# A change to a kernel

A Trainium2 kernel in Tile. Each change is traced through the code before it is run; then its result is given, and at the end why.

## The inputs

From the reference program:

~~~python
D_MODEL = 1024
BATCH = 1
SEQ = 2048
DEPTH = 1
DEC_BATCH = 8
DEC_SEQ = 4
PAST_LEN = 16384
PAGE_SIZE = 128
MIX_WIDTH = D_MODEL
SSM_WIDTH = MIX_WIDTH // 2
SSM_GROUP = 16
SSM_GROUPS = SSM_WIDTH // SSM_GROUP
SSM_STATE = 64
RET_WIDTH = MIX_WIDTH - SSM_WIDTH
RET_HEADS = 4
RET_HEAD_DIM = RET_WIDTH // RET_HEADS
RET_CHUNK = 128
ROPE_BASE = 10000.0
MEM_LEN = 256
MEM_HEADS = 4
MEM_HEAD_DIM = D_MODEL // MEM_HEADS
D_FF = 4 * D_MODEL
PROJ_WIDTH = SSM_WIDTH + 4 * RET_WIDTH
EPS = 1e-6
DT_MIN = 1e-3
DT_MAX = 1e-1
kernel_name = "hymba_s5_retnet_memxattn_step"
F32 = jnp.float32
~~~

The reference program's inputs, by name, type and shape:

~~~text
x_prompt: float32 [1, 2048, 1024]
x_sample: float32 [8, 4, 1024]
mem_prompt: float32 [1, 256, 1024]
state_s5_re: float32 [1, 8, 32, 64]
state_s5_im: float32 [1, 8, 32, 64]
state_ret: float32 [1, 8, 4, 128, 128]
cache_mem_k: float32 [1, 8, 256, 4, 256]
cache_mem_v: float32 [1, 8, 256, 4, 256]
g_mix: float32 [1, 1024]
w_in: float32 [1, 1024, 2560]
lam_re: float32 [1, 32, 64]
lam_im: float32 [1, 32, 64]
log_dt: float32 [1, 32]
b_re: float32 [1, 32, 64, 16]
b_im: float32 [1, 32, 64, 16]
c_re: float32 [1, 32, 16, 64]
c_im: float32 [1, 32, 16, 64]
d_skip: float32 [1, 512]
w_glu: float32 [1, 512, 512]
ret_gn: float32 [1, 512]
w_out: float32 [1, 1024, 1024]
g_xattn: float32 [1, 1024]
g_mem: float32 [1, 1024]
w_mq: float32 [1, 1024, 1024]
w_mk: float32 [1, 1024, 1024]
w_mv: float32 [1, 1024, 1024]
w_mo: float32 [1, 1024, 1024]
g_mlp: float32 [1, 1024]
w_up: float32 [1, 1024, 4096]
w_down: float32 [1, 4096, 1024]
g_final: float32 [1024]
~~~

## The kernel

This version passes the check below. Parts that the changes do not touch are left out, as marked.

~~~python
from collections import deque
from contextlib import ExitStack
import numpy as np
import concourse.bass as bass
import concourse.tile as tile
from concourse import mybir
from concourse._compat import with_exitstack
F32 = mybir.dt.float32
F32R = mybir.dt.float32r
I32 = mybir.dt.int32
AF = mybir.ActivationFunctionType
ALU = mybir.AluOpType
PSUM = bass.MemoryType.PSUM
DRAM = bass.MemoryType.DRAM
P = 128
D = 1024
# ... lines 17 to 20 left out
BT = 512
NBLK = SEQ // BT
SB = 1
TM_ = BT + NS
KT = D // P
HEADS = 4
# ... lines 27 to 36 left out
HQ = TM_ // 2
JOBS = ("A11", "A12", "S2", "S1", "S3", "S4", "A22")
GAMMA = [1.0 - 2.0 ** (-5.0 - h) for h in range(HEADS)]
SET = {"e_v": 0, "e_v1": 2, "e_u": 1, "e_u1": 1, "e_q": 2, "e_q0": 1, "e_k": 1, "e_k0": 0, "e_g": 2, "e_g0": 1,
# ... lines 41 to 44 left out
    "x_qm": 1, "x_pm": 2, "x_qs": 2, "x_vm": 1, "x_p1": 0, "x_p2": 0, "x_t1": 2, "x_t2": 2, "x_t3": 1, "x_sq": 2,
    "x_rq": 1, "x_sr": 2, "lo": 0, "l_mk": 0, "l_mv": 0, "l_wq": 0, "l_wo": 0, "l_q": 0, "l_k": 0, "l_g": 1,
    "l_o": 0, "l_o1": 5, "l_mo": 2, "l_mo1": 1, "l_up": 5, "l_dn": 0, "l_s0": 0, "l_s1": 2, "l_s2": 0, "l_s3": 4,
    "l_gl": 0, "n_cl": 21, "n_fa": 2, "n_u": 4, "n_g": 4, "ml1": 2350, "ml2": -1050, "ld1": -1150, "sc1": -550,
    "sb1": 300, "sb2": 650, "sb3": 200, "sb4": 700, "sb5": -350, "sb7": 150, "sb8": 400, "sg1": 350, "sg2": 300,
    "sw1": 500, "re2": 300, "re3": 400, "re4": -600, "re5": 550, "rs2": 950, "rs3": 100, "rs4": -550, "rs5": 200,
    "lc1": 3100, "kv1": 7400, "at0": -1000, "at1": 0, "at2": 1200, "at3": -1500, "at5": 2050, "sk1": 1700,
# ... lines 52 to 58 stand in the diff
        self.raw = self.hl = self.lo = self.again = self.into = None
        self.tag = tag
        self.keep = False
class Side:
    def __init__(self, gen, wake):
        self.gen, self.wake, self.last, self.done = gen, wake, 0.0, False
class Model:
    RATE = {"V": (65.0, 1.042), "A": (80.0, 0.834), "G": (140.0, 2.11)}
    def __init__(self):
        self.free = dict(V=0.0, A=0.0, G=0.0, SP=0.0, DMA=0.0)
        self.bufs, self.rings, self.last, self.table = {}, {}, 0.0, None
    def name(self, tile, ring, bufs):
        self.bufs[tile.name] = dict(w={}, r={}, prev=None, ring=(self.rings.setdefault(ring, []), bufs))
        return tile
    def where(self, ap):
        dims = [tuple(d) for d in ap.ap]
        p0 = p1 = 0
        lo = ap.offset
        if ap.space != DRAM:
            row, n = dims.pop(0)
            if row:
                p0, lo = divmod(lo, row)
            p1 = p0 + n
        dims = sorted((abs(s), n) for s, n in dims if n > 1)
        w = 1 + sum((n - 1) * s for s, n in dims[:-1])
        s, n = dims[-1] if dims else (1, 1)
        return p0, p1, lo, lo + (n - 1) * s + w, s, w
    @staticmethod
    def meet(x, y):
        if x[1] and (x[1] <= y[0] or y[1] <= x[0]) or x[3] <= y[2] or y[3] <= x[2]:
            return False
        if x[4] == y[4] and x[5] <= x[4] and y[5] <= y[4]:
            d = (y[2] - x[2]) % x[4]
            return d < x[5] or x[4] - d < y[5]
        return True
    def buf(self, ap):
        d = self.bufs.setdefault(ap.name, dict(w={}, r={}, prev=None, ring=None))
        if d["ring"] is not None:
            ring, bufs = d["ring"]
            d["prev"] = ring[-bufs] if len(ring) >= bufs else None
            ring.append(ap.name)
            d["ring"] = None
        return d
    @staticmethod
    def lag(a, b):
        if a == "DMA":
            return 950.0
        if b == "DMA":
            return 1200.0
        if "PE" in (a, b):
            return 0.0 if a == b else 210.0
        return 90.0 if a == "G" else 140.0
    def after(self, eng, outs, ins, look=False):
        t = 0.0
        for ap in ins:
            x = self.where(ap)
            for y, (u, e) in self.buf(ap)["w"].items():
                if u > t - 1000.0 and self.meet(x, y):
                    t = max(t, u + self.lag(e, eng))
        for ap in outs:
            x, d = self.where(ap), self.buf(ap)
            for k in "wr":
                for y, (u, e) in d[k].items():
                    if e != eng and u > t - 1000.0 and self.meet(x, y):
                        t = max(t, u + self.lag(e, eng))
            p = self.bufs.get(d["prev"])
            if p is not None:
                for k in "wr":
                    for u, e in p[k].values():
                        if e != eng:
                            t = max(t, u + self.lag(e, eng))
                if not look:
                    d["prev"] = None
        return t
    def note(self, eng, outs, ins, end):
        for k, aps in (("w", outs), ("r", ins)):
            for ap in aps:
                self.buf(ap)[k][self.where(ap)] = (end, eng)
    def ready(self, *aps):
        return max((u + self.lag(e, "V") for ap in aps for u, e in self.buf(ap)["w"].values()), default=0.0)
    def done(self, eng, name, outs, ins, func=None):
# ... lines 140 to 142 left out
        if name == "dma_start":
            t = self.free["SP"] = max(self.free["SP"] + 60.0, self.after("DMA", outs, ins) - 1200.0)
            t = max(t + 1200.0, self.free["DMA"])
            end = t + 91.0 + 4.0 * n * outs[0].shape[0] / 360.0
            self.free["DMA"] = end
# ... lines 148 to 150 left out
        end = max(self.free[eng], self.after(eng, outs, ins)) + c + r * n
# ... lines 152 to 154 left out
        self.free[eng] = end
        self.last = max(self.last, end)
        self.note(eng, outs, ins, end)
class Engine:
    def __init__(self, model, eng, key):
        self.model, self.eng, self.key = model, eng, key
    def __getattr__(self, name):
        f = getattr(self.eng, name)
        def call(*args, **kw):
            outs = [x for x in ([kw["out"]] if "out" in kw else list(args[:1])) + [kw.get("accum_out")] if x is not None]
            ins = [x for x in list(args[0 if "out" in kw else 1:]) + [v for k, v in kw.items() if k not in ("out", "accum_out")]
                   if isinstance(x, bass.AP)]
            self.model.done(self.key, name, outs, ins, args[2] if name == "activation" else None)
            return f(*args, **kw)
        return call
class Either:
    def __init__(self, model, engines, key):
        self.model, self.engines, self.key = model, engines, key
    def __getattr__(self, name):
        def call(*args, **kw):
            i = SET[self.key]
            if i == 2:
                out = kw["out"] if "out" in kw else args[0]
                ins = [x for x in list(args[1:]) + [kw.get("in0"), kw.get("in1")] if isinstance(x, bass.AP)]
                n = int(np.prod(out.shape[1:]))
                when = []
                for e in self.engines:
                    c, r = Model.RATE[e.key]
                    when.append(max(self.model.free[e.key], self.model.after(e.key, [out], ins, True)) + c + r * n)
                i = int(when[1] < when[0])
            return getattr(self.engines[i], name)(*args, **kw)
        return call
class Pool:
    def __init__(self, model, pool, name):
        self.model, self.pool, self.key = model, pool, name
    def tile(self, shape, dt, tag, name, bufs=1):
        return self.model.name(self.pool.tile(shape, dt, tag=tag, name=name, bufs=bufs), (self.key, tag), bufs)
class Order:
    def __init__(self, model, load, split):
        self.clock, self.sides, self.model, self.load, self.split = 0.0, [], model, load, split
        self.far = 2
    def spawn(self, gen, *aps):
        s = Side(gen, max(self.clock, self.model.ready(*aps)))
        self.sides.append(s)
        return s
    def resume(self, s):
        last, self.model.last = self.model.last, 0.0
        try:
            x = next(s.gen)
            s.last = self.model.last + (SET[x] if isinstance(x, str) else 200)
            if x is None or isinstance(x, str):
                s.wake = max(self.clock, s.last)
            elif isinstance(x, list):
                s.wake = max(self.clock, self.model.ready(*x))
            else:
                s.wake = max(s.wake, self.clock) + x
        except StopIteration:
            s.done = True
            self.sides.remove(s)
        self.model.last = max(last, self.model.last)
    def work(self, out, ins, cost):
        self.clock = max(self.clock, self.model.after("PE", [out], ins)) + cost
        self.model.note("PE", [out], ins, self.clock)
    def poll(self):
        while True:
            due = [s for s in self.sides if s.wake <= self.clock]
            if not due:
                return
            self.resume(min(due, key=lambda s: s.wake))
    def join(self, s):
        self.until(lambda: s.done)
    def until(self, cond):
        while not cond():
            self.resume(min(self.sides, key=lambda x: x.wake))
    def finish(self, todo):
        for u in todo:
            if u.lo is not None:
                u.lo()
                u.lo = None
    def run(self, main):
        todo, end = deque(), False
        while True:
            while not end and sum(i.src is not None for i in todo) < AHEAD + self.far:
                i = next(main, None)
                if i is None:
                    end = True
                    break
                todo.append(i)
            if not todo:
                break
            units = [i for i in todo if i.src is not None]
            it = todo.popleft()
            if it.src is not None:
                for n, u in enumerate(units[:AHEAD + self.far]):
                    if u.raw is None:
                        u.raw = self.load(u.src, u.into)
                    if n <= AHEAD - it.tight and u.hl is None:
                        u.hl, u.lo = (self.keep if u.keep else self.split)(u.raw, u.eng)
                    if n == 0 and u.lo is not None:
                        u.lo()
                        u.lo = None
                for n, _ in enumerate(it.fn(it.hl)):
                    self.poll()
                    if n == SET[it.tag]:
                        self.finish(todo)
                self.finish(todo)
            elif it.again is not None:
                for _ in it.fn(it.again.hl):
                    self.poll()
            elif it.side is not None:
                self.join(it.side())
            elif it.cond is not None:
# ... lines 267 to 270 left out
        while self.sides:
            self.join(self.sides[0])
@with_exitstack
def tile_decoder_step(ctx: ExitStack, tc: tile.TileContext, ins: dict, outs: dict):
    nc = tc.nc
    model = Model()
    V, A, G, SY = (Engine(model, e, k) for e, k in ((nc.vector, "V"), (nc.scalar, "A"), (nc.gpsimd, "G"), (nc.sync, "SP")))
    T = nc.tensor
    def E(key):
        return Either(model, (V, G), key)
    def lasting(name, **kw):
        return Pool(model, ctx.enter_context(tc.tile_pool(name=name, bufs=1, **kw)), name)
    const, wpool, dram, com, psum = (lasting("const"), lasting("wpool"), lasting("dram", space=DRAM), lasting("com"),
                                     lasting("psum", space=PSUM))
# ... lines 285 to 287 left out
    A.activation(warm, ones, AF.Square)
# ... lines 289 to 291 left out
    def ctile(name, shape, now=False):
# ... lines 293 to 295 left out
        else:
            late.append((t, name))
# ... lines 298 to 312 left out
    V.tensor_scalar(gnh, ret_gn, 0.5, None, op0=ALU.mult)
# ... lines 314 to 316 left out
    cat_d = dram.tile([KT, P, NTOK], F32, tag="cat_d", name="cat_d")
# ... lines 318 to 327 left out
    def dense(name="dn"):
        return psum.tile([P, 512], F32, tag="dn", name=name, bufs=4)
    def aux(name="ax"):
        return psum.tile([P, 512], F32, tag="ra", name=name, bufs=2)
    side, held = ["sa"], {"zps": False}
# ... lines 333 to 335 left out
    def xin():
        return com.tile([P, TM_], F32, tag="x", name="x", bufs=3)
    def act():
        return com.tile([P, 2, TM_], F32R, tag="act", name="act", bufs=NA)
    def zact():
        return com.tile([P, 2, TM_], F32R, tag="z", name="z", bufs=4)
    def load_unit(src, into=None):
        raw = into() if into else wpool.tile([P, 1024], F32, tag="raw", name="raw", bufs=3)
# ... lines 344 to 351 left out
    def split_unit(raw, eng, pool=None, tag="whl", bufs=NW):
# ... lines 353 to 362 left out
    od = Order(model, load_unit, split_unit)
# ... lines 364 to 392 left out
        V.tensor_tensor(out=t, in0=y, in1=y, op=ALU.mult)
        V.scalar_tensor_tensor(out=t, in0=t, scalar=-0.1875, in1=x, op0=ALU.mult, op1=ALU.mult)
        V.scalar_tensor_tensor(out=y, in0=t, scalar=0.5625, in1=y, op0=ALU.add, op1=ALU.mult)
        V.tensor_tensor(out=t, in0=y, in1=y, op=ALU.mult)
        V.scalar_tensor_tensor(out=t, in0=t, scalar=1.0 / 0.140625, in1=x, op0=ALU.mult, op1=ALU.mult)
        V.scalar_tensor_tensor(out=t, in0=t, scalar=-10.0 / 3.0, in1=t, op0=ALU.add, op1=ALU.mult)
        V.scalar_tensor_tensor(out=y, in0=t, scalar=5.0, in1=y, op0=ALU.add, op1=ALU.mult)
# ... lines 400 to 432 left out
    def spread(dst, rs, t, last=None, row=None):
        nt = min(t, BT) // P
        b = aux("sp")
        if row is not None:
            W = [8, 4, P]
# ... lines 438 to 456 left out
    def s5_setup(sp):
# ... lines 458 to 477 left out
        mul, add, sub = ALU.mult, ALU.add, ALU.subtract
# ... lines 479 to 525 left out
        bufs = []
# ... lines 527 to 603 left out
        tt(a, b_, add, out=a)
# ... lines 605 to 706 left out
    def all_tables(jt, fhf, fl, hpi):
        W = [P, 4, 129]
        jb = jt.unsqueeze(1).to_broadcast(W)
        for b in range(4):
            by = lambda f: f[:, 4 * b:4 * b + 4].unsqueeze(2).to_broadcast(W)
# ... lines 712 to 742 left out
    def pt(name, shape, tag, bufs=1, dt=F32):
        return pool[name].tile(list(shape), dt, tag=tag, name=tag, bufs=bufs)
    def call(f):
        return Item(f)
# ... lines 747 to 869 left out
        return com.tile(list(shape), F32, tag=f"xr{i % NX}", name=name)
    def shared_acc():
        return com.tile([P, TM_], F32, tag="acc", name="acc")
    def mk(shape, tag, bufs=1, dt=F32):
# ... lines 874 to 877 left out
    def mb(shape, tag, bufs=1, dt=F32):
# ... lines 879 to 889 left out
    def mix_take(B, k, x, rest=None):
# ... lines 891 to 902 left out
        else:
            sq = mk((P, TM_), "tmp", 3)
# ... lines 905 to 921 left out
    def mix_scale(B):
        t, c0, acc = B["t"], B["c0"], B["acc"]
# ... lines 924 to 943 left out
            raw = wpool.tile([P, 1024], F32, tag="raw", name="raw", bufs=3)
# ... lines 945 to 1069 left out
    def s5_chain(B):
# ... lines 1071 to 1098 left out
        if B["sample"]:
# ... lines 1100 to 1103 left out
            W = [NS, 4, 4, 32]
# ... lines 1105 to 1108 left out
                    V.tensor_tensor(out=ue, in0=B["us"][:, 4 * be:4 * be + 4].unsqueeze(2).to_broadcast(W),
                                    in1=stm.unsqueeze(1).unsqueeze(3).to_broadcast(W), op=ALU.mult)
# ... lines 1111 to 1119 left out
        for be in range(4):
# ... lines 1121 to 1137 left out
        V.tensor_tensor(out=A_, in0=vr, in1=co1, op=ALU.mult)
        V.tensor_tensor(out=B_, in0=vi, in1=si1, op=ALU.mult)
        E("x_s1").tensor_tensor(out=A_, in0=A_, in1=B_, op=ALU.add)
        V.tensor_tensor(out=C_, in0=vr, in1=si1, op=ALU.mult)
        yield "sb1"
        V.tensor_tensor(out=B_, in0=vi, in1=co1, op=ALU.mult)
# ... lines 1144 to 1171 left out
        py = aux2("py")
# ... lines 1173 to 1228 left out
        A.activation(gl, y, AF.Square, scale=4.0)
# ... lines 1230 to 1232 left out
        A.activation(gl, gl, AF.Tanh, scale=4.0 * 0.7978845608028654)
        yield "sg2"
        V.scalar_tensor_tensor(out=gl, in0=gl, scalar=1.0, in1=y, op0=ALU.add, op1=ALU.mult)
# ... lines 1236 to 1282 left out
    def retention(B, h, H, last):
        while any(not s.done for s in last):
# ... lines 1285 to 1297 left out
        V.tensor_tensor(out=scs, in0=psc.rearrange("p (a b) -> p a b", a=4),
                        in1=rmask[:, h, :].unsqueeze(1).to_broadcast([P, 4, P]), op=ALU.mult)
# ... lines 1300 to 1304 left out
        prev = [S[h]] + [Sv[:, c, :] for c in range(3)]
# ... lines 1306 to 1315 left out
        V.scalar_tensor_tensor(out=S[h], in0=prev[3], scalar=gc, in1=pkv[:, cs[3]], op0=ALU.mult, op1=ALU.add)
# ... lines 1317 to 1338 left out
        V.scalar_tensor_tensor(out=sg[:, :BT], in0=pt_, scalar=gnh[:, h:h + 1], in1=gate[:, :BT],
                               op0=ALU.mult, op1=ALU.mult)
# ... lines 1341 to 1411 left out
    def glu_items(B):
        t, c0 = B["t"], B["c0"]
        yield Item(None, side=lambda: B["s5"])
        for u in range(2):
            def done(oo, out, u=u):
# ... lines 1417 to 1422 left out
                th = mk((P, TM_), "tmp", 3)
# ... lines 1424 to 1431 left out
        yield call(lambda: B.__setitem__("glu", True))
    def mixer_items():
        yield opener("mixa")
        yield call(mix_init)
        yield opener("s5s")
        first = list(proj_v(blk[0]))
        def start():
            M["set"] = od.spawn(s5_setup(pool["s5s"]))
            blk[0]["ld"] = od.spawn(first_load(blk[0], first, M["set"]))
            od.resume(blk[0]["ld"])
            blk[0]["ld"].wake = 1e18
        yield call(start)
        for B in blk:
            nxt = blk[B["b"] + 1] if B["b"] + 1 < NBLK else None
            yield from first if B["b"] == 0 else proj_v(B)
            n, m = (HEADS, HEADS) if nxt is not None else (SET["n_u"], SET["n_g"])
            for h in range(HEADS + 1):
                if h == m and B["b"]:
                    yield from glu_items(blk[B["b"] - 1])
                if nxt is None and h >= HEADS - 2:
                    def early(h=h):
                        if h == HEADS - 2:
                            M["ld"] = od.spawn(mem_load())
                        od.resume(M["ld"])
                    yield call(early)
                if h == n:
                    if nxt is not None:
                        yield call(lambda N=nxt: mix_begin(N))
# ... lines 1460 to 1462 left out
            if B["b"] == 0:
# ... lines 1464 to 1466 left out
                yield call(lambda: blk[0].__setitem__("s5", od.spawn(s5_chain(blk[0]), blk[0]["uT"])))
        yield Item(None, side=lambda: rets[-1])
# ... lines 1469 to 1472 left out
        for n, it in enumerate(mem_items()):
            if n > 6 and n % 5 < 2:
                it.into = lambda n=n: more(n % 5)
            if n == 7:
                yield call(lambda: setattr(od, "far", 2 + SET["n_fa"]))
            if n == 28:
                yield call(lambda: setattr(od, "far", 2))
            if n == SET["n_cl"]:
                M["hold"] = True
                yield call(lambda: blk[0].__setitem__("cl", od.spawn(cat_load(blk[0]))))
            yield it
            if n == 27:
                yield call(lambda: M.pop("hold"))
        yield from out_items(blk[0])
        yield call(lambda: od.spawn(late_chain(blk[0])))
        yield from glu_items(blk[-1])
        def finish():
            while od.sides:
                od.join(od.sides[0])
            SY.dma_start(outs["s5s"], blk[SB]["hn"])
# ... lines 1493 to 1496 left out
        yield call(finish)
        yield closer("mixb")
        yield closer("mixa")
    def rk(shape, tag, bufs=1, dt=F32):
        return pt("rest", shape, tag, bufs, dt)
    def actl():
        return rk((P, 2, TM_), "actl", NL, F32R)
    def squares(B, o, t, lo=0):
        x, c = B["x"][o], slice(lo, t)
        if o == 0:
            if lo == 0:
                B["acc"] = shared_acc()
            A.activation(B["acc"][:, c], x[:, c], AF.Square)
        elif lo:
            if o > 1:
                V.tensor_tensor(out=B["acc"][:, c], in0=B["acc"][:, c], in1=B["sq"][:, c], op=ALU.add)
            B["sq"] = rk((P, TM_), "relu", 2)
            A.activation(B["sq"][:, c], x[:, c], AF.Square)
        else:
            sq = rk((P, TM_), "relu", 2) if "rest" in pool else xin()
            A.activation(sq[:, c], x[:, c], AF.Square)
            (V if "tail" in B else E("x_rq")).tensor_tensor(out=B["acc"][:, c], in0=B["acc"][:, c], in1=sq[:, c], op=ALU.add)
    def rest_stats(B, tag, t):
        cols = tok_cols(B["acc"], t)
        if t > BT:
            cols.append((B["acc"][:, BT:t], NS))
        return stats(pool["rest"], B["acc"], cols, tag)
# ... lines 1524 to 1526 left out
    def normed_split(B, o, gain, hs, t):
        hs[o] = a = act() if o < KT - 4 or "rest" not in pool else zact()
# ... lines 1529 to 1531 left out
    def normed(B, o, gain, hs, t):
        B["lo"].append(normed_split(B, o, gain, hs, t))
        squares(B, o, t)
# ... lines 1535 to 1538 left out
    def cat_load(B):
        t, c0 = B["t"], B["c0"]
        B["cats"], cs = [], []
        def dma():
            ci = xin()
            SY.dma_start(ci[:, :t], cat_d[len(cs), :, c0:c0 + t])
            cs.append(ci)
        dma()
        dma()
        for k in range(KT):
            if k == NA - 4 and B["b"] == 0:
# ... lines 1550 to 1555 stand in the diff
            split(a[:, :, :t], cs[k][:, :t])
            B["cats"].append(a)
    def x_load(B, ks):
        for k in ks:
            x = wide(KT * B["b"] + k, (P, TM_), "x")
            SY.dma_start(x[:, :B["t"]], ins["xT"][k, :, B["c0"]:B["c0"] + B["t"]])
            B.setdefault("x", []).append(x)
    def late_norm(B, n=KT):
# ... lines 1564 to 1567 left out
        for j in B["late"][:n]:
            squares(B, j, B["t"])
        del B["late"][:n]
    def late_chain(B):
        while B["late"]:
            late_norm(B, 1)
            yield "lc1"
    def out_items(B):
        B["hs"] = [None] * KT
        B["late"] = late = []
        B["lo"] = []
        yield Item(None, side=lambda: B["cl"])
        if B["b"] == 0:
            yield call(lambda: x_load(B, range(KT)))
        for o in range(KT):
            def done(_, out, o=o):
# ... lines 1584 to 1587 left out
                if B["sample"]:
                    if o == 0:
                        M["xs"] = rk((P, KT, NS), "xs")
                    G.tensor_copy(M["xs"][:, o], B["x"][o][:, BT:TM_])
                if B["more"]:
                    G.tensor_copy(B["x"][o][:, BT:TM_], M["xs"][:, o])
                if o < 2 or KT - 4 <= o < KT - 1 and B["b"] > 0:
                    normed(B, o, g_xat, B["hs"], B["t"])
                else:
                    late.insert(0, o) if o == KT - 1 and B["b"] > 0 else late.append(o)
                if o == KT - 1 and B["b"] > 0:
                    late_norm(B)
            yield fm_item(ins["w_out"][o], one, lambda: B["cats"], B["t"], done, eng=ve("e_o1" if o % 2 else "e_o"), tag="l_o1" if o % 2 else "l_o")
    def score_items(B, h):
        keep = []
        def hold(hl):
            keep.append(hl.rearrange("p s (k m) -> p s k m", k=4))
            yield
        def both(hl):
            ws = keep + [hl.rearrange("p s (k m) -> p s k m", k=4)]
            ks = (0, 1, 4, 5, 6, 7, 2, 3)
            for pair in range(2):
# ... lines 1610 to 1616 left out
                for n, (k, j) in enumerate(order):
                    t = 2 * pair + j
                    for i, (a, b) in enumerate(PASSES):
                        mm(out[j], B["hs"][k][:, a, t * P:(t + 1) * P], ws[k // 4][:, b, k % 4, :],
# ... lines 1621 to 1623 left out
                od.spawn(softmax(B, h, pair, out), *out)
# ... lines 1625 to 1628 left out
    def softmax(B, h, pair, out):
        while "sc" not in B:
            yield 200
        sc, pr = B["sc"], slice(2 * pair, 2 * pair + 2)
        if pair == 0:
            while h and B.get("ad", 0) < h:
                yield 200
            B["p", h] = rk((P, 4, MEM), "p")
            B["pm", h] = [rk((P, 4), x) for x in ("mx", "nb", "sm")]
# ... lines 1638 to 1641 left out
        V.scalar_tensor_tensor(out=nb[:, pr], in0=mx[:, pr], scalar=-1.0, in1=sc[:, pr],
                               op0=ALU.mult, op1=ALU.mult)
# ... lines 1644 to 1656 left out
        for m in range(2):
# ... lines 1658 to 1662 left out
            res.append(a)
# ... lines 1664 to 1666 left out
    def att_scale(B):
        yield SET["at0"]
        rs = rest_stats(B, "nx", B["t"])
        B["sc"] = sc = rk((P, 4), "sc")
        V.tensor_scalar(sc, rs[:, :4], 1.0 / 16.0, None, op0=ALU.mult)
        if B["sample"]:
            M["ssc"] = rk((NS, 1), "ssc")
            V.tensor_scalar(M["ssc"], rs[:NS, 4:5], 1.0 / 16.0, None, op0=ALU.mult)
    def sample_keep(B):
        M["hss"] = t = rk((P, 2, NB, 2, NS), "pmk", 1, F32R)[:, 0]
        for k in range(KT):
            G.tensor_copy(t[:, k], B["hs"][k][:, :, BT:TM_].bitcast(F32))
# ... lines 1679 to 1730 left out
        V.tensor_tensor(out=s1, in0=ps[:NS], in1=s1, op=ALU.add)
# ... lines 1732 to 1740 left out
        V.tensor_tensor(out=q[:, :, :, 1], in0=src, in1=q[:, :, :, 0].bitcast(F32), op=ALU.subtract)
# ... lines 1742 to 1747 left out
        V.tensor_tensor(out=x, in0=pp.rearrange("p (o c) -> p o c", o=4), in1=x, op=ALU.add)
# ... lines 1749 to 1764 left out
        V.tensor_tensor(out=s1, in0=ss[:NS], in1=s1, op=ALU.add)
        mx, sm = rk((NS, 1), "smx"), rk((NS, 1), "ssm")
        V.tensor_reduce(mx, s1, axis=mybir.AxisListType.X, op=ALU.max)
        V.tensor_scalar(mx, mx, sc, -1.0, op0=ALU.mult, op1=ALU.mult)
        A.activation(s1, s1, AF.Exp, bias=mx, scale=sc, accum_out=sm)
        V.reciprocal(sm, sm)
        V.tensor_scalar(s1, s1, sm, None, op0=ALU.mult)
# ... lines 1772 to 1789 left out
        V.tensor_tensor(out=o1, in0=ps[:NS], in1=o1, op=ALU.add)
# ... lines 1791 to 1796 left out
        V.tensor_tensor(out=o[:, :, 1], in0=src, in1=o[:, :, 0].bitcast(F32), op=ALU.subtract)
# ... lines 1798 to 1810 left out
    def mo_last(B, u, ahead):
# ... lines 1812 to 1815 left out
        def both(hl):
            ws = {HEADS - 2: keep, HEADS - 1: several(hl, 4, 2)}
# ... lines 1818 to 1836 left out
    def attention_items(B):
# ... lines 1838 to 1857 left out
        last = [list(mo_last(B, u, ahead)) for u in range(2)]
        for u in range(2):
            yield from last[u]
    def mlp_items(B, nxt):
# ... lines 1862 to 1864 left out
        def mlp_scale():
            yield SET["ms0"]
            rs = rest_stats(B, "nm", t)
            yield "ms1"
            rb = rk((P, TM_), "rb")
            yield from spread(rb, rs, t, 4, rk((P, TM_), "sq"))
# ... lines 1871 to 1873 left out
        def up_items(g):
            a_of[g] = res = []
            for m in range(4):
                def done(_, out):
                    def ev():
                        a = actl()
                        r, r2 = rk((P, TM_), "relu", 2), rk((P, TM_), "sq")
# ... lines 1881 to 1883 left out
                        A.activation(a[:, 0, :t], r[:, :t], AF.Square)
# ... lines 1885 to 1887 left out
                        res.append(a)
                    ev() if "mrb" in B else pend.append(ev)
                yield fm_item(ins["w_up"][4 * g + m], one, lambda: B["hm"], t, done, eng=ve("e_up1" if m % 2 else "e_up"), tag="l_up")
        def down_items(g):
            parts = [(0, BT // 2), (BT // 2, BT)] if g == 7 and B["last"] else [(0, t)]
            kept = {}
            for lo, hi in parts:
                for u in range(4):
                    def done(oo, out, u=u, lo=lo, hi=hi):
                        o = 2 * u + oo
                        add_to(B["x"][o], out)
                        if g == 7:
                            squares(B, o, hi, lo)
# ... lines 1901 to 1909 left out
                if g == 7:
                    def fin(lo=lo, hi=hi):
                        if lo:
                            od.join(B["fin"])
                        B["fin"] = od.spawn(final(B, lo, hi), B["acc"])
                    yield call(fin)
        def hidden(g, c):
            h, ops = t // 2, a_of[g]
            b11, b12, b21, b22 = (c[:, :, i, :h] for i in range(4))
            def sub(out, a, b):
                for k in range(2):
                    G.tensor_tensor(out=out[:, k], in0=a[:, k], in1=b[:, k], op=ALU.subtract)
            def keep(name, src):
                before = divmod(7 * g + JOBS.index(name) - NL, 7)
                while g and B["prog"] < 14 * before[0] + 8 + before[1]:
# ... lines 1925 to 1929 left out
                for k in range(2):
                    G.tensor_tensor(out=a[:, k, 1, :h], in0=src[:, k], in1=a[:, k, 0, :h].bitcast(F32), op=ALU.subtract)
                ops[name] = a
                yield SET["q_h"]
            yield [c]
            t2 = rk((P, 2, HQ), "t2")[:, :, :h]
            yield from keep("A11", b11)
            sub(b11, b12, b11)
            sub(t2, b22, b11)
            yield from keep("A12", b21)
            sub(b21, b21, t2)
            yield from keep("S2", t2)
            sub(b12, b22, b12)
# ... lines 1943 to 1946 left out
        def up_seven(g):
            a_of[g] = {}
            c_of = {}
            for m in range(4):
                def done(_, out, m=m):
                    def ev():
                        if m == 0:
                            c_of[0] = rk((P, 2, 4, HQ), "hc")
                        c = c_of[0]
                        r = rk((P, TM_), "relu", 2)
# ... lines 1957 to 1960 left out
                        for i in range(2):
                            G.tensor_tensor(out=c[:, m // 2, 2 * (m % 2) + i, :t // 2], in0=v[:, i], in1=v[:, i], op=ALU.mult)
                        if m == 3:
                            hid[g] = od.spawn(hidden(g, c))
                    if m == 0 and g:
                        while not hid[g - 1].done:
                            od.resume(hid[g - 1])
                    ev() if "mrb" in B else pend.append(ev)
                yield fm_item(ins["w_up"][4 * g + m], one, lambda: B["hm"], t, done, eng="v2", tag="l_up")
        def seven(g, u, name, st):
            h = t // 2
            def job(w):
                v = w.rearrange("p s (k m c) -> p s k m c", k=2, m=2)
                while name not in a_of[g]:
                    od.resume(hid[g])
                for m in range(2):
                    if name in ("A11", "S1"):
                        st[name, m] = (aux2 if name == "S1" and not held["zps"] else dense)("m7")
                    ps = st["S1" if name in ("S1", "S4") else "A11", m] if name != "A12" else aux("m7")
                    for k in range(2):
                        for i, (a, b) in enumerate(PASSES):
                            mm(ps[:, :h], v[:, a, k, m, :], a_of[g][name][:, k, b, :h],
                               start=(name in ("A11", "A12", "S1") and k + i == 0), stop=(k == 1 and i == 2), skip_group_check=True)
                        yield
                    o = 4 * u + m + (2 if name in ("A22", "S1", "S3") else 0)
# ... lines 1986 to 1997 stand in the diff
                st = {}
                for name in JOBS:
                    src = {"A11": ("w", 0), "A22": ("w", 1), "A12": ("w", 3), "S2": ("s", 0), "S1": ("s", 1),
                           "S3": ("s", 2), "S4": ("s", 3)}[name]
                    jobs.append((seven(g, u, name, st), src + (2 * g + u,)))
            for a, b in zip(jobs[0::2], jobs[1::2]):
                def fn(hl, a=a, b=b):
                    for i, j in enumerate((a, b)):
# ... lines 2006 to 2012 stand in the diff
                if i.src is not None and int((n + 1) * part) == int(n * part):
                    continue
                if B["sample"]:
                    for _ in range(WHEN.count(count[0])):
                        yield from next(smp)
                count[0] += 1
# ... lines 2019 to 2026 stand in the diff
            if g < 7:
                yield from mixed((up_seven if use[g + 1] else up_items)(g + 1))
            if g == 6 and nxt is not None:
                def pre():
                    nxt["cl"] = od.spawn(cat_load(nxt))
                    x_load(nxt, range(NX - KT))
                yield call(pre)
            yield from mixed(down_seven(g), 4.0 / 7.0 + 1e-6) if use[g] else mixed(down_items(g))
# ... lines 2035 to 2038 left out
    def sums():
        for n in range(16):
            for h in (slice(0, 256), slice(256, 512)):
                q = rk((P, 4, 256), "wsum")
                SY.dma_start(q, ins["w_s"][n][:, :, h])
                yield [q]
                yield SET["ws1"]
                for out, a, b, op in ((1, 1, 2, ALU.add), (2, 0, 2, ALU.subtract), (0, 1, 0, ALU.subtract),
                                      (3, 3, 0, ALU.subtract)):
                    G.tensor_tensor(out=q[:, out], in0=q[:, a], in1=q[:, b], op=op)
                    yield SET["ws"]
                yield [q]
                yield SET["ws1"]
                SY.dma_start(s_d[n][:, :, h], q)
                yield SET["ws2"]
            summed.add(n)
    def seven_src(a, b):
        def src(x):
            while x[0] == "s" and x[2] not in summed:
                od.resume(M["sums"])
            return (ins["w_s"] if x[0] == "w" else s_d)[x[2]]
        def get():
            if a[0] == b[0] and a[2] == b[2]:
                return [src(a)[:, a[1]:b[1] + 1:b[1] - a[1]]]
            return [src(x)[:, x[1]].rearrange("p (a b) -> p a b", a=1) for x in (a, b)]
        return get
    def final(B, lo, hi):
        n, c, more, x = hi - lo, slice(lo, min(hi, BT)), hi > BT, B["x"]
        end = B["last"] and hi == BT
        cols = [(B["acc"][:, i:i + P], P) + ((B["sq"][:, i:i + P],) if lo else ())
                for i in range(lo, min(hi, BT), P)]
        if more:
            cols.append((B["acc"][:, BT:hi], NS))
        if not end:
            yield SET["fi0"]
        rs = stats(pool["rest"], B["acc"], cols, "nf")
        if end:
            for o in (2, 5, 7):
                A.activation(x[o][:, lo:hi], x[o][:, lo:hi], AF.Copy, scale=g_fin[:, o:o + 1])
        else:
            yield "fi1"
        rf = rk((P, TM_), "rb")
        ps = yield from spread(rf, rs, n, 4, rk((P, TM_), "sq") if n >= BT else None)
        if not end:
            yield "fi2"
        for i, o in enumerate((0, 2, 1, 3, 5, 4, 6, 7) if end else range(KT)):
            xo = x[o][:, lo:hi]
            if end:
                if o in (2, 5, 7):
                    G.tensor_tensor(out=xo, in0=xo, in1=rf[:, :n], op=ALU.mult)
                else:
                    V.scalar_tensor_tensor(out=xo, in0=xo, scalar=g_fin[:, o:o + 1], in1=ps[:, :n],
                                           op0=ALU.mult, op1=ALU.mult)
            elif o % 3 == 2 or B["last"] and o % 3 == 1:
                A.activation(xo, xo, AF.Copy, scale=g_fin[:, o:o + 1])
                G.tensor_tensor(out=xo, in0=xo, in1=rf[:, :n], op=ALU.mult)
            else:
                V.scalar_tensor_tensor(out=xo, in0=xo, scalar=g_fin[:, o:o + 1], in1=rf[:, :n],
                                       op0=ALU.mult, op1=ALU.mult)
            (A if end and i % 2 else SY).dma_start(outs["yT"][o, :, B["b"] * BT + lo:B["b"] * BT + c.stop], x[o][:, c])
            if more:
                SY.dma_start(outs["yT"][o, :, SEQ:], x[o][:, BT:hi])
            if not end:
                yield 900 if B["last"] else 700
    def rest_items():
        yield opener("rest")
        yield call(lambda: M.__setitem__("sums", od.spawn(sums())))
        yield call(lambda: setattr(od, "keep", lambda raw, eng: split_unit(raw, eng, pool["rest"], "kv", 1)))
        for B in blk:
            nxt = blk[B["b"] + 1] if B["b"] + 1 < NBLK else None
            yield from attention_items(B)
            yield from mlp_items(B, nxt)
            if nxt is not None:
                yield from out_items(nxt)
    def everything():
        yield from mixer_items()
        yield from rest_items()
    with tc.manual_schedule():
        od.run(everything())
        pool.pop("rest_cm").__exit__(None, None, None)
def _columns(prompt, sample):
    n = (SB + 1) * BT
    return np.concatenate([prompt[:n], sample, prompt[n:]], 0)
def _constants():
    f = np.float32
    out = {"ident": np.eye(P, dtype=f)}
    lg = np.log((1.0 - 2.0 ** (-5.0 - np.arange(HEADS))).astype(f)).astype(np.float64)
    i = np.arange(P, dtype=np.float64)
    m = np.zeros((P, HEADS, P))
    for h in range(HEADS):
        m[:, h, :] = np.where(i[:, None] <= i[None, :], np.exp(-(i[:, None] + 1) * lg[h]), 0.0)
# ... lines 2130 to 2139 left out
    for h in range(HEADS):
        ok = (tb[:, None] == tb[None, :]) & (tt[:, None] <= tt[None, :])
        sm[:, h, :] = np.where(ok, np.exp(-(tt[:, None] + 1) * lg[h]), 0.0)
# ... lines 2143 to 2161 left out
def _layout(i):
    a = {k: np.asarray(v) for k, v in i.items()}
# ... lines 2164 to 2166 left out
    out["xT"] = c(x.T).reshape(KT, P, NTOK)
    out["memT"] = c(a["mem_prompt"].reshape(MEM, D).T).reshape(KT, P, MEM)
# ... lines 2169 to 2209 left out
_OUTS = {"yT": (KT, P, NTOK), "mkT": (KT, P, MEM), "mvT": (KT, P, MEM), "s5p": (2, P, 16), "s5s": (P, 2, 16, NB),
         "retP": (HEADS, P, P), "retS": (HEADS, P, NB, P)}
def kernel(**inputs):
    import concourse.bacc as _bacc
    from concourse.bass_utils import run_bass_kernel_spmd as _run
    arrays = {**_layout(inputs), **_constants()}
    nc = _bacc.Bacc("TRN2", target_bir_lowering=False, num_devices=1, dynamic_dma_scratch_size=1024)
    ins = {k: nc.dram_tensor("in_" + k, v.shape, mybir.dt.from_np(v.dtype), kind="ExternalInput").ap()
           for k, v in arrays.items()}
    outs = {k: nc.dram_tensor("out_" + k, s, F32, kind="ExternalOutput").ap() for k, s in _OUTS.items()}
    with tile.TileContext(nc) as tc:
        tile_decoder_step(tc, ins, outs)
    r = _run(nc, [{"in_" + k: v for k, v in arrays.items()}], core_ids=[0])
# ... lines 2223 to 2233 left out
~~~

## The check

Each version is built for the chip and then run in the instruction-level simulator with its race detector on. The run must end, and the outputs must be finite and agree with the reference within bounds. A version can fail by a data race, a semaphore race, a deadlock, NaN or inf, wrong values, a read of memory that it has not written, or a refusal by the build. The simulator fills memory that was never written with NaN and refuses most reads of bytes that still belong to an earlier tile. Tile gives a tile its slot at its first write; tiles of one tag take their slots in the order in which the code first writes them, while other ready work may be reordered; a deadlock over slots is found when the kernel is built. The race detector takes semaphore waits and drains, with what follows from them, as order. Queue order serves between TensorE's matmuls and transposes, except in the row-tile case below; on another engine it does not order a compute instruction's write after an earlier compute instruction's read, whatever the distance. It also counts as data races, when nothing orders them, two engines on one PSUM bank and 32-partition quadrant, reads included; two matmuls from different row tiles of one tiling mode into one bank and quadrant; and two Pool instructions in which different Q7 cores both read or both write the same 16 partitions, the cores being counted from each operand's start partition. A wait on an engine's compute instruction covers its earlier compute instructions. Most reads of SBUF or PSUM bytes last written under another tensor's name are refused, padding included.

## Change 1, to the kernel above

~~~diff
--- before.py
+++ after.py
@@ -52,7 +52,7 @@
     "sr1": -200, "sp1": 1350, "sx1": 2400, "sx2": 50, "so1": 450, "ms0": 700, "ms1": -1200, "fi0": 700, "fi1": 2750,
     "fi2": 3600, "q1": 200, "sa1": -550, "sa2": 400, "st1": 100, "st2": 700, "st3": -350, "st4": 350, "st5": 150,
     "st6": 1000, "st7": -1500, "tb1": -450, "tb2": 450, "tb3": 1450, "tb4": 150,
-    "l_ds": 4, "x_hs": 2, "x_hq": 2, "x_hl": 2, "q_h": 250, "ws": 700, "ws1": 1500, "ws2": 5000}
+    "l_ds": 4, "x_hs": 2, "x_hq": 2, "x_hl": 2, "q_h": 250, "ws": 700, "ws1": 3000, "ws2": 12000, "cl0": 1500, "sq0": 300}
 class Item:
     def __init__(self, fn, src=None, eng=None, side=None, cond=None, tight=False, tag="lo"):
         self.fn, self.src, self.eng, self.side, self.cond, self.tight = fn, src, eng, side, cond, tight
@@ -1550,6 +1550,8 @@
                 while "hold" in M:
                     yield 500
             yield [cs[k]]
+            if B["b"] > SB + 1:
+                yield SET["cl0"]
             if k + 2 < KT:
                 dma()
             a = act()
@@ -1986,12 +1988,26 @@
                     lo = h if name in ("S2", "S4", "S1", "S3") else 0
                     V.tensor_tensor(out=B["x"][o][:, lo:lo + h], in0=ps[:, :h], in1=B["x"][o][:, lo:lo + h], op=ALU.add)
                     if name == "A22" and g == 7:
-                        if B["last"] and u:
-                            B["tail"] = True
-                        squares(B, o - 2, t)
-                        squares(B, o, t)
+                        B["sqs"].extend((o - 2, o))
+                        if o == 2:
+                            B["acc"] = shared_acc()
+                            B["ssq"] = od.spawn(squares_chain(B))
                 B["prog"] = 14 * g + 7 * u + JOBS.index(name) + 1
             return job
+        def squares_chain(B):
+            for k in range(KT):
+                while len(B["sqs"]) <= k:
+                    yield 300
+                x = B["x"][B["sqs"][k]]
+                yield [x]
+                if k == 0:
+                    A.activation(B["acc"][:, :t], x[:, :t], AF.Square)
+                    continue
+                sq = rk((P, TM_), "relu", 2)
+                A.activation(sq[:, :t], x[:, :t], AF.Square)
+                yield [sq, B["acc"]]
+                (V if B["last"] and k > 3 else G).tensor_tensor(out=B["acc"][:, :t], in0=B["acc"][:, :t], in1=sq[:, :t], op=ALU.add)
+                yield SET["sq0"]
         def down_seven(g):
             jobs = []
             for u in range(2):
@@ -2006,7 +2022,10 @@
                         yield from j[0](hl[:, :, 512 * i:512 * i + 512])
                 yield Item(fn, seven_src(a[1], b[1]), "v2", tag="l_ds")
             if g == 7:
-                yield call(lambda: B.__setitem__("fin", od.spawn(final(B, 0, t), B["acc"])))
+                def fin():
+                    od.join(B["ssq"])
+                    B["fin"] = od.spawn(final(B, 0, t), B["acc"])
+                yield call(fin)
         def mixed(items, part=1.0):
             for n, i in enumerate(items):
                 yield i
@@ -2019,8 +2038,8 @@
         count, smp = [0], sample_items()
         yield call(lambda: B.__setitem__("ms", od.spawn(mlp_scale(), B["acc"])))
         hid = {}
-        B["prog"] = 0
-        use = [B["b"] > 0] * 8
+        B["prog"], B["sqs"] = 0, []
+        use = [B["b"] > SB] * 8
         yield from (up_seven if use[0] else up_items)(0)
         yield Item(None, side=lambda: B["ms"])
         for g in range(8):
~~~

### Trace

1. The hunks, in order.
 - `SET`: `ws1` 3000, `ws2` 12000, new keys `cl0` and `sq0`.
 - `cat_load`: an extra yield for `B["b"] > SB + 1`, i.e. block 3, between `yield [cs[k]]` and `dma()`.
 - `seven`: at g=7 `A22`, `squares(...)` becomes an append to `B["sqs"]`; at o=2 a new `acc` tile and a spawned `squares_chain`; `B["tail"]` is no longer set.
 - `squares_chain`: tags `acc` (1 slot) and `relu` (2 slots), engines A, G, V.
 - `down_seven`: `fin` joins `B["ssq"]`, then spawns `final`.
 - `mlp_items`: `B["sqs"]` initialised; `use` is true for blocks 2 and 3 only, so block 1 takes `up_items` and `down_items`.

2. Delays. `resume` handles an int by `s.wake = max(s.wake, self.clock) + x`, so `SET["cl0"]` and `SET["sq0"]` are legal yields. They shift the order in which code is issued, not any data. Slower sums: could block 2 load `s_d` before it is written? `while x[0] == "s" and x[2] not in summed: od.resume(M["sums"])` forces the producer first, and `summed.add(n)` follows both stores. Closed; Tile orders store and load on the DRAM tile.

3. `cat_load`, block 3. Trip 0: tiles 0 and 1 are already requested, then `[cs[0]]`, 1500, `dma()` for tile 2. `xin` has three slots; trip 1 requests tile 3, into tile 0's slot, after `split` of `cs[0]` was issued on trip 0. The yield stands before both, so that order is kept. The last trips have `k + 2 < KT` false and request nothing.

4. `sqs` by hand. For `A22`, `o = 4 * u + m + 2`. u=0: o=2 appends (0,2); o=3 appends (1,3). u=1: o=6 appends (4,6); o=7 appends (5,7). That is eight entries, each of 0..7 once. Spawn and `shared_acc()` happen at o=2 only, which is the first. `B["sqs"]` is set when `mlp_items` reaches its body, before any job.

5. Are the x values final when squared? Output o-2 receives its products from the earlier jobs of the u, `A22` being last in `JOBS`. `B["x"][o]` itself is added just above the append. Both writes are issued before the chain reads them, as they were before the old `squares` calls. Tile makes the read wait on the V add.

6. Chain trips. k=0: `A.activation(B["acc"][:, :t], ...)` writes all t columns of the new tile. k=1: `sq` is allocated and written at once by A, then the add reads acc and sq over the same `:t`. k=4 and on, in block 3: the add moves from G to V; all three operands are in SBUF, so both engines may do it, and the crossing is a dependency on tile acc that Tile sees. k=7 ends after its yield. `sq` of trip k is read by code issued before the `sq` of trip k+1 is allocated, so two `relu` slots suffice.

7. Does anyone else take `relu` or `acc` in this window? `up_seven` is the other `relu` user; at g=7 `if g < 7` issues no further ups. `out_items(nxt)` calls `squares`, but follows `mlp_items(B)`, whose `fin` has joined the chain. The old acc's reader is `mlp_scale`, joined by `side=lambda: B["ms"]`. The new acc therefore has one writer chain and one reader, `final`.

8. Can the join spin for ever? `fin` runs as a main item, not inside a side, so no generator is re-entered. All eight entries exist by then, so `while len(B["sqs"]) <= k` falls through. `until` resumes the smallest wake; other sides waiting with yields move their wakes forward, so the chain gets its turn.

9. `final` reads acc after the join. `cols` takes `B["acc"][:, i:i + P]`, plus `[:, BT:hi]` when hi exceeds BT; both lie inside `:t`. `B["sq"]` is read only if lo is nonzero, and here lo=0. Could next block's `squares(nxt, 0)` allocate acc before the stats are issued? The pending G adds, about 1.2 µs each, give `final` a start some 5 µs after the last job, near the end of the next block's first output. The old code had four adds pending at about the same place. If the new tile came first, ACT's write would wait for stats on a ready tile; the printed lines show no link from those stats back to that ACT write. No cycle is shown.

10. Block 1 on the plain path. Block 0 runs the same functions. `down_items` at g=7 calls `squares(B, o, hi, lo)`; with o=0 it makes acc. `parts` is one range since block 1 is not last, so `fin` never needs a previous `B["fin"]`. `B["ssq"]` is unused there.

11. Sample items. Block 1 appears to be the sample block, and `WHEN.count(count[0])` triggers by count. Plain downs give four weight items per g plus a call at g=7. The seven path gave seven pair items at part 4/7: n=0..6 yields int steps at four of them, plus the call at n=7, which has no src and counts. Ups give four either way. The counts agree, so every sample piece is still issued. The sample tags are left out, so a clash with `up_items`' `sq` tag cannot be checked.

12. Transition from plain to seven moves from blocks 0/1 to blocks 1/2. At g=0 `keep` skips its wait by `while g and`; the plain `actl` readers of block 1 were all issued by its last down. The same form of hand-over is used, with `prog` reset to 0.

13. `tail` missing: `(V if "tail" in B else E("x_rq"))` is a membership test, hence harmless. No new tag is added, so space is unchanged.

14. Weighing. The riskiest access is `final`'s read of acc after a chain spread over A, G and V; `od.join(B["ssq"])` closes it in issue order and Tile's dependencies in time. What remains is slot contention between the sample pieces and the plain path in unseen lines. No fault is shown by the printed code; a pass is the forecast, with a slot deadlock as the next likeliest.

Verdict before the run: it passes the check (chance of passing: 75 in 100).

### Result

The version passed the check. It also gave the right result on a Trainium2 chip.

## Why change 1 passed

A near version deadlocked:

~~~text
DeadlockException: Deadlock detected!
Tile raw_23393 (needed by I-23394, InstDMACopy from kernel.py::168) is waiting for a slot of tag 'raw' (without tag= or offset=, a tile's tag is its name) of pool 'wpool' (bufs=3); all of that tag's slots are held by raw_23257, raw_23300, raw_23341.
Tile acc_23294 (needed by I-23295, InstActivation from kernel.py::168) is waiting for a slot of tag 'acc' (without tag= or offset=, a tile's tag is its name) of pool 'com' (bufs=1); all of that tag's slots are held by acc_23109.
If the tiles on a line above must be live at the same time, raise bufs= for their tag or give some of them another tag.
  line 2276, in kernel: with tile.TileContext(nc) as tc:
~~~

From that version to this one (the hunks that bear on the fault; 3 others are left out):

~~~diff
--- before.py
+++ after.py
@@ -2031,10 +2009,4 @@
                 (V if B["last"] and k > 3 else G).tensor_tensor(out=B["acc"][:, :t], in0=B["acc"][:, :t], in1=sq[:, :t], op=ALU.add)
                 yield SET["sq0"]
-            B["sqd"] = True
-        def final_seven(B):
-            while "sqd" not in B:
-                yield 200
-            yield [B["acc"]]
-            yield from final(B, 0, t)
         def down_seven(g):
             jobs = []
@@ -2051,5 +2023,8 @@
                 yield Item(fn, seven_src(a[1], b[1]), "v2", tag="l_ds")
             if g == 7:
-                yield call(lambda: B.__setitem__("fin", od.spawn(final_seven(B))))
+                def fin():
+                    od.join(B["ssq"])
+                    B["fin"] = od.spawn(final(B, 0, t), B["acc"])
+                yield call(fin)
         def mixed(items, part=1.0):
             for n, i in enumerate(items):
~~~

The easiest place to break is the single `acc` slot of pool `com`. The next block's `squares` allocates it at `o == 0` with `shared_acc()`, while this block's `squares_chain` still has squares and adds to issue and `final` still has its statistics to issue. If the new tile's write is placed in the code first, it needs the release of the old tile, and the release needs accesses placed later.

`od.join(B["ssq"])` prevents the larger part. All eight trips of the chain are issued before `final` is spawned and before the first `done` of `out_items(nxt)` runs, although `run` may have loaded some of its weights ahead. Where a next block exists, `final` then still waits for the modelled end of the writes to `acc`, because it is spawned with `B["acc"]`, and after that for `SET["fi0"]`, before its reads of `acc`.

The near version spawned `final_seven`, which polled `"sqd"`, and let the main sequence run on. Its message matches: `acc_23294`, needed by an `InstActivation`, waits while `acc_23109` holds the slot, with `raw_23393` stuck behind three held `raw` slots. Likely `acc_23294` belongs to block 3 and `acc_23109` to block 2's chain; the message names neither, nor the access still owed. That `acc` has one slot comes from the message; that a tile is released only after all its accessors comes from Tile. The delay between the join and the statistics is still settled by the kernel's own timing model.

The trace in hindsight. The forecast was right. Steps 7 and 8 decided it: the join is in the main sequence, and the chain can end there. 

Step 9 raised the right danger but closed it weakly. "No cycle is shown" leans on left-out lines, those of `stats`, and its "some 5 µs" is an estimate. The 1.2 µs per G add recounts to 140 + 2.11 × 544 = 1288 ns in block 2, about 1.3 µs. The near version shows that a new `acc` waiting on the old one can end in a build deadlock, though its unissued access may be the chain's rather than only the statistics. The pass settles that this version builds. Step 11's sample count recounts to four steps out of seven pairs; its tag doubt, resting on left-out lines, is settled by the pass.

To carry over. When work on a one-slot tile is moved into a side generator, check that every access of the old tile is issued before the main sequence can reach the next tile's first write; a join in the main sequence does this for the accesses of the side it joins, while a spawned waiter that polls a flag does not. Here the reads in `final` stay outside the join.
